# A change to a kernel

A Trainium2 kernel in Tile. Each change is traced through the code before it is run; then its result is given, and at the end why.

## The inputs

From the reference program:

~~~python
D_MODEL = 2048
BATCH = 1
SEQ = 256
DEPTH = 1
MLA_HEADS = 8
MLA_Q_RANK = 512
MLA_KV_RANK = 512
MLA_NOPE_DIM = 128
MLA_ROPE_DIM = 64
MLA_V_DIM = 128
MLA_WIDTH = MLA_HEADS * MLA_V_DIM
MLA_IN = MLA_Q_RANK + MLA_KV_RANK + MLA_ROPE_DIM
ROPE_THETA = 10000.0
Q_BLOCK = 128
RWKV_HEAD = 64
RWKV_HEADS = 16
RWKV_WIDTH = RWKV_HEADS * RWKV_HEAD
DECAY_RANK = 96
ICLR_RANK = 96
RWKV_SIZES = [RWKV_WIDTH, RWKV_WIDTH, RWKV_WIDTH, DECAY_RANK, DECAY_RANK, ICLR_RANK, ICLR_RANK]
RWKV_IN = sum(RWKV_SIZES)
GN_EPS = 64e-5
NORM_EPS = 1e-6
IN_SIZES = [MLA_IN, RWKV_IN, MLA_WIDTH, RWKV_WIDTH, D_MODEL, D_MODEL]
D_IN = sum(IN_SIZES)
kernel_name = "hybrid_mla_rwkv7_gated_encoder_block"
_first_inputs = setup_inputs
_narrow_inputs = setup_inputs
~~~

The reference program's inputs, by name, type and shape:

~~~text
x: float32 [1, 256, 2048]
g_pre: float32 [2048]
w_in: float32 [2048, 10688]
mla_q_norm: float32 [512]
mla_wq_b: float32 [512, 1536]
mla_kv_norm: float32 [512]
mla_wkv_b: float32 [512, 2048]
rwkv_mu: float32 [3456]
rwkv_w0_f: float32 [1024]
rwkv_w2_f: float32 [96, 1024]
rwkv_w0_b: float32 [1024]
rwkv_w2_b: float32 [96, 1024]
rwkv_a0_f: float32 [1024]
rwkv_a2_f: float32 [96, 1024]
rwkv_a0_b: float32 [1024]
rwkv_a2_b: float32 [96, 1024]
rwkv_k_k: float32 [1024]
rwkv_k_a: float32 [1024]
rwkv_r_k: float32 [16, 64]
rwkv_gn_g: float32 [1024]
rwkv_gn_b: float32 [1024]
w_br_mla: float32 [1024, 2048]
w_br_rwkv: float32 [1024, 2048]
w_out: float32 [2048, 2048]
g_post: float32 [2048]
~~~

## The kernel

This version passes the check below. Parts that the changes do not touch are left out, as marked.

~~~python
from contextlib import ExitStack
import numpy as np
import concourse.bass as bass
from concourse import mybir
from concourse._compat import with_exitstack
F32 = mybir.dt.float32
F32R = mybir.dt.float32r
AF = mybir.ActivationFunctionType
ALU = mybir.AluOpType
AX = mybir.AxisListType
PSUM = bass.MemoryType.PSUM
S = 256
D = 2048
KT = D // 128
RW0 = 1088
ZM0, ZR0, GM0, GR0 = 4544, 5568, 6592, 8640
KAPPA = float(np.exp(-0.5))
QSCALE = float(192.0 ** -0.5)
V_GPRE, V_QN, V_KVN, V_MU, V_MUL = 0, 16, 20, 24, 48
V_W0F, V_A0F, V_KK, V_KA, V_RK, V_GNG, V_GNB, V_N = 52, 68, 84, 92, 100, 108, 116, 124
SLOT = {'P': 0.03, 'A': 0.06, 'D': 0.08, 'G': 0.1, 'S': 0.1}
S0 = 1.5
GPRE, MIX = 4, [0, 1, 1, 1]
UN = 8
SQ = ['AAAA', 'DDDD']
SC = ['GGAD', 'GGDA']
WLG = [2, 4]
RK = 2
WARM = 12
KEEP, KEEP2 = 6, 9
NQ = 1
NW, NRAW, NSPL = 19, 3, 3
class Streams:
    LAG = {"P": 0.25, "A": 0.12, "D": 0.12, "G": 0.12, "S": 2.0}
    def __init__(self):
        self.free = dict.fromkeys("PADGS", 0.0)
        self.live = []
        self.used = dict.fromkeys("PADGS", 0.0)
        self.table = None
    def add(self, gen, rank, t=0.0):
        s = [gen, rank, t, None]
        self.live.append(s)
        self._next(s, None)
        return s
    def _next(self, s, value):
        try:
            s[3] = s[0].send(value)
        except StopIteration:
            self.live.remove(s)
    @staticmethod
    def where(g):
        n = g.__name__
        while g.gi_yieldfrom is not None:
            n += f":{g.gi_frame.f_lineno}"
            g = g.gi_yieldfrom
        return f"{n}:{g.gi_frame.f_lineno}"
# ... lines 57 to 96 left out
    def __init__(self, tiles):
        self.tiles = list(tiles)
    def take(self, keep=0):
        yield ("W", lambda: len(self.tiles) > keep)
        return self.tiles.pop(0)
    def give(self, *tiles):
        self.tiles.extend(tiles)
def cA(n, aps=0):
    return 0.1 + 0.83e-3 * n + 0.09 * aps
def cD(n):
    return 0.08 + 1.04e-3 * n
def cD2(n):
    return 0.07 + 0.55e-3 * n
def bc(ap, shape):
    return ap.broadcast_to(shape)
# ... lines 112 to 133 left out
):
    nc = tc.nc
    pool = ctx.enter_context(tc.tile_pool(name="sb", bufs=1))
    pps = ctx.enter_context(tc.tile_pool(name="pp", bufs=1, space=PSUM))
    ctx.enter_context(tc.manual_schedule())
    cnt = [0]
    def sb(shape, tag, bufs=1, dt=F32):
        cnt[0] += 1
        return pool.tile(list(shape), dt, tag=tag, bufs=bufs, name=f"{tag}_{cnt[0]}")
    act, dve, pe, gp = nc.scalar, nc.vector, nc.tensor, nc.gpsimd
    def tt(o, a, b, op):
        dve.tensor_tensor(out=o, in0=a, in1=b, op=op)
    def stt(o, a, s, b, op0, op1):
        dve.scalar_tensor_tensor(out=o, in0=a, scalar=s, in1=b, op0=op0, op1=op1)
    def ts(o, a, s1, s2, op0=ALU.mult, op1=ALU.add):
        dve.tensor_scalar(out=o, in0=a, scalar1=s1, scalar2=s2, op0=op0, op1=op1)
# ... lines 150 to 162 left out
    W = Free(works[:-1])
    MB = Free(pps.tile([128, 512], F32, tag=f"m{i}", bufs=1, name=f"m{i}") for i in range(5))
    DB = Free(pps.tile([128, 512], F32, tag=f"d{i}", bufs=1, name=f"d{i}") for i in range(3))
# ... lines 166 to 171 left out
    QP = Free(qpads)
    def w2d(t):
        return t[:, 0:512].rearrange("p (j c) -> p j c", j=2)
    def w4(t):
        return t[:, 0:512].rearrange("p (j q c) -> p j q c", j=2, q=4)
    def w65(t):
        return t.rearrange("p (j q c) -> p j q c", j=2, q=4)
    def p2(t):
        return t.rearrange("p (j c) -> p j c", j=2)
    def col(t, c):
        return t[:, c:c + 1]
    O = Streams()
# ... lines 184 to 198 left out
    def add_task(parts, begin, end, ready=None, again=None):
        t = (len(chunks), len(parts), begin, end, ready, again)
        for p in parts:
            c = Chunk()
            c.load, c.pairs, c.steps = p
            c.t = c.at = 0.0
            chunks.append(c)
        tasks.append(t)
    def dma_stream():
        i = 0
        before = {0: [("x", 0, 1)], 1: [("kr", 0, 2)], 2: [("x", 1, 1)], 3: [("kr", 2, 6), ("x", 2, 2)],
                  5: [("x", 4, 2), ("x", 6, 2)], 6: [("kr", 8, 8)]}
        O.free["S"] = S0
        while True:
            for what, k, n in before.get(i, ()):
                if what == "x":
                    e = yield ("S", 0.73 * n, 0.0)
                    C = slice(256 * k, 256 * (k + n))
# ... lines 217 to 232 left out
    def split_beside(c, raw, p, t):
        n, src, dst, need = p
        yield ("W", lambda: need in have)
        e = yield ("A", cA(n), max(t, have[need]))
        act.copy(dst(c.hi), src(raw))
        e = yield ("G", 0.4, e)
        gp.tensor_tensor(out=dst(c.lo), in0=src(raw), in1=dst(c.hi).bitcast(F32), op=ALU.subtract)
        c.e.append(e)
# ... lines 241 to 267 left out
    def mm_stream():
        n = 0
        while True:
# ... lines 271 to 276 left out
            for i in range(c0, c0 + nch):
                c = chunks[i]
                yield ("W", lambda: done["split"] > i)
                for (cost, fn, *need) in c.steps:
                    if need:
                        yield ("W", lambda: need[0]() is not None)
                        yield ("T", need[0]())
                    yield ("P", cost, max(c.at, need[0]()) if need else c.at)
                    fn(banks, c.hi, c.lo)
                c.end = O.free["P"] + 0.1
                done["mm"] = i + 1
            O.add(end(banks), 1, O.free["P"] + 0.25)
            if again:
                for i in range(c0, c0 + nch):
                    for cost, fn in again[0][i - c0]:
                        yield ("P", cost, 0.0)
                        fn(banks, chunks[i].hi, chunks[i].lo)
                O.add(again[1](banks), 1, O.free["P"] + 0.25)
            n += 1
            done["tasks"] = n
    def plain(n):
        return [(n, lambda t: t[:, 0:n], lambda t: t[:, 0:n])]
    def cm_task(src, nk, xhi, xlo, mt, wd, end, kc=4, load_fn=None, ready=None, kready=None, k_first=0,
# ... lines 300 to 303 left out
        if first_alone:
            k0s[1:1] = [1]
        for i, k0 in enumerate(k0s):
            kc = (k0s + [nk])[i + 1] - k0
            def load(raw, k0=k0, kc=kc):
                if load_fn:
                    load_fn(raw, k0, kc)
                else:
                    nc.sync.dma_start(raw[:, 0:kc * wd].rearrange("p (k c) -> p k c", k=kc), src[:, k0:k0 + kc])
            steps = []
            for k in range(k0, k0 + kc):
                def mm(banks, hi, lo, k=k, k0=k0, kc=kc):
                    hi = hi[:, 0:kc * wd].rearrange("p (k c) -> p k c", k=kc)[:, k - k0]
                    lo = lo[:, 0:kc * wd].rearrange("p (k c) -> p k c", k=kc)[:, k - k0]
                    for i, (c, m) in enumerate(mt):
                        o = p2(banks[i // 2])[0:m, i % 2]
                        last = k == nk - 1 and (i % 2 == 1 or i == len(mt) - 1)
                        pe.matmul(o, hi[:, c:c + m], xhi(k), start=k == k_first and i % 2 == 0, stop=False)
                        pe.matmul(o, hi[:, c:c + m], xlo(k), start=False, stop=False)
                        pe.matmul(o, lo[:, c:c + m], xhi(k), start=False, stop=last)
                steps.append((len(mt) * 3 * 0.109, mm) + (((lambda k=k: kready(k)),) if kready else ()))
            parts.append((load, list(pairs(k0, kc)) if pairs else plain(kc * wd), steps))
        def take():
            b = []
            for _ in range(nb):
                b.append((yield from DB.take()))
            return b
        add_task(parts, begin or take, end, ready)
    HX = (lambda k: hhi[:, k]), (lambda k: hlo[:, k])
    PAIR = [(0, 128), (128, 128)]
    def in_task(c0, end, w=256, mt=PAIR, **kw):
        cm_task(w_in_v[:, :, c0:c0 + w], KT, *HX, mt, w, end, **kw)
# ... lines 336 to 349 left out
    def two_parts(v, hi, lo, n=512):
        yield ("A", cA(n))
        act.copy(hi, v)
        yield ("D", cD(n))
        tt(lo, v, hi.bitcast(F32), ALU.subtract)
    def take_r(count=2, keep=0):
        n = []
        for _ in range(count):
            n.append(works.index((yield from W.take(keep))))
        return n, [sb([128, 520], f"work{i}", dt=F32R) for i in n]
    def give_r(n):
        for i in n:
            works[i] = sb([128, 520], f"work{i}")
            W.give(works[i])
    have = {}
    def ev_first(b):
        yield ("W", lambda: "R" in have)
        r = have["R"][:, 0:256].rearrange("p (o c) -> p o c", o=1)
        have["part"] = []
        for p, m in zip(b, (96, 128)):
            t = yield from W.take()
            yield ("D", cD(512))
            tt(w2d(t)[0:m], p2(p)[0:m], bc(r[0:m], [m, 2, 256]), ALU.mult)
            DB.give(p)
            have["part"].append(t)
        W.give(have["R"])
    def ev_second(b):
        yield ("W", lambda: len(have.get("part", ())) == 2)
        for p, m, t, B in zip(b, (96, 128), have["part"], (DB, MB)):
            yield ("D", cD(512))
            tt(w2d(t)[0:m], w2d(t)[0:m], p2(p)[0:m], ALU.add)
            B.give(p)
        yield from ev_wd(have["part"][0])
        yield from ev_ad(have["part"][1])
    def ev_wd(b):
        t_ = yield from W.take()
        t = w2d(t_)[0:96]
        yield from mix(w2d(b), 96, V_MUL, t)
        W.give(b)
        yield ("A", cA(512), None, "exp")
        act.activation(t, t, AF.Tanh)
        yield from two_parts(t, *tw)
        W.give(t_)
        have["twd"] = True
    def ev_ad(b):
# ... lines 395 to 402 left out
        R = slice(96, 128)
# ... lines 404 to 412 left out
        for i in range(4):
            yield ("A", cA(256))
            act.copy(kr[32 * i:32 * i + 32], t[:, i % 2])
        W.give(s_, t_)
        have["kr"] = True
    def rwkv_tasks(Q, **kw):
        for n, nm in ((1, "k"), (0, "r"), (2, "v")):
            def end(b, n=n, nm=nm):
                t = yield from W.take(KEEP)
                yield from mix(p2(b[0]), 128, V_MU + 8 * n + 2 * Q, w2d(t))
                DB.give(*b)
                have[nm, Q] = t
            in_task(RW0 + 1024 * n + 256 * Q, end, **kw)
    def ev_z(b, o):
        z = p2(b[0])
        t = yield from W.take()
        yield ("A", cA(512), None, "exp")
        act.activation(w2d(t), z, AF.Tanh, scale=0.5)
        yield ("D", cD(512))
        stt(o, w2d(t), 1.0, z, ALU.add, ALU.mult)
        W.give(t)
        DB.give(*b)
    def z_task(c0, key):
        def end(b):
            t = yield from W.take(KEEP)
            yield from ev_z(b, w2d(t))
            have[key] = t
        in_task(c0, end)
    def gate_mla_task(g):
        def end(b):
            yield ("A", cA(512), None, "exp")
            act.activation(m16[:, 2 * g:2 * g + 2], p2(b[0]), AF.Tanh, scale=0.5)
            DB.give(*b)
        in_task(GM0 + 256 * g, end)
    def low_rank_task(c0, key):
        def end(b):
            t = yield from W.take(KEEP)
            yield ("A", cA(512))
            act.copy(w2d(t), p2(b[0]))
            DB.give(*b)
            have[key] = t
        in_task(c0, end)
    def rotate(p, o):
        s = yield from W.take(1)
        t = yield from W.take(1)
        for i in range(4):
            yield ("A", cA(256))
            act.copy(s[32 * i:32 * i + 32, 0:256], p[32 * (i ^ 1):32 * (i ^ 1) + 32])
        yield ("D", cD(256))
        tt(t[:, 0:256], p, rope[:, 0], ALU.mult)
# ... lines 463 to 467 left out
    def rsqrt(xv, y, s, n=512):
        yield ("A", cA(n), None, "rsqrt")
        act.activation(y, xv, AF.Abs_reciprocal_sqrt)
        yield ("A", cA(n))
        act.activation(s, y, AF.Square)
        yield ("D", cD(n))
        tt(s, xv, s, ALU.mult)
        yield ("A", cA(n))
        act.activation(s, s, AF.Copy, bias=1.5, scale=-0.5)
    def head_sums(v, m):
        n, (hi, lo) = yield from take_r()
        yield from two_parts(v, w2d(hi), w2d(lo))
        yield ("P", 0.44)
        for j in range(2):
            pe.matmul(p2(m)[:, j], bdr, w2d(hi)[:, j], start=j == 0, stop=False)
            pe.matmul(p2(m)[:, j], bdr, w2d(lo)[:, j], start=False, stop=j == 1)
        give_r(n)
    R64 = (slice(0, 64), slice(64, 128))
    Hs, B1, B2 = slice(64, 128), slice(64, 96), slice(96, 128)
    class Quad:
        pass
    quads = [Quad() for _ in range(4)]
    for q_ in quads:
        q_.ar = [None, None]
        q_.pc = [None, None]
        q_.front = 0
        q_.done = q_.w2 = q_.w2_free = q_.u8_free = False
        q_.kds, q_.bon, q_.kb, q_.arp = [], None, None, None
    def front_k(Q):
        z = quads[Q]
        yield ("W", lambda: ("k", Q) in have and (Q == 0 or quads[Q - 1].u8_free))
        k = w2d(have["k", Q])
        a = yield from W.take()
# ... lines 501 to 505 left out
        yield from head_sums(av, m)
        b = yield from W.take()
        c = yield from W.take()
        yield ("D", cD(512))
        ts(av, p2(m), 1e-24, 0.0, ALU.max, ALU.add)
        MB.give(m)
        yield from rsqrt(av, w2d(b), w2d(c))
        yield ("D", cD(512))
        tt(w2d(c), w2d(b), w2d(c), ALU.mult)
        for j in range(2):
            yield ("D", cD(256))
            stt(av[:, j], k[:, j], col(vd, V_KK + 2 * Q + j), w2d(c)[:, j], ALU.mult, ALU.mult)
        W.give(b, c)
        z.nkk = a
        have["nkk", Q] = True
    def front_v(Q):
        z = quads[Q]
        yield ("W", lambda: ("v", Q) in have and (Q == 0 or quads[Q - 1].done))
        v = w2d(have["v", Q])
        r_ = yield from W.take()
        vr = w2d(r_)
        yield ("A", cA(512))
        act.copy(vr, v[:, :, ::-1])
        z.uv = []
        for q in range(0, 4, 2):
            m = yield from MB.take()
            mv = m.rearrange("p (a c) -> p a c", a=4)
            e = yield ("P", 0.45)
            for d, vs in ((0, v), (1, vr)):
                for j in range(2):
                    pe.transpose(mv[:, d * 2 + j], vs[:, j, q * 64:q * 64 + 128], ident)
            for R in R64:
                u = sb([128, 8, 64], "uv", 4)
                gp.memset(u[64:128], 0.0)
                yield ("A", cA(512), e)
                act.copy(u[0:64].rearrange("p a c -> p (a c)"), m[R])
                z.uv.append(u)
            MB.give(m)
        W.give(r_)
        z.front += 1
    def front_d(Q, d):
        z = quads[Q]
        yield ("W", lambda: done["split"] >= 4 * d + 5 if Q == 0 else quads[Q - 1].u8_free)
        if d == 1:
            yield ("W", lambda: ("nkk", Q) in have)
        rv = (lambda t: t) if d == 0 else (lambda t: t[:, :, ::-1])
        v4 = lambda t: t.rearrange("p j (q c) -> p j q c", c=64)
        fl = lambda t: t[:, 0:520]
        raw = krw[d] if Q == 0 else (yield from W.take())
        e = yield ("G", 2.1, O.free["P"] if Q == 0 else None)
        for i, w in enumerate(((w2_f, a2_f), (w2_b, a2_b))[d]):
            gp.dma_start(w2d(raw)[0:96, i], w[:, 256 * Q:256 * Q + 256])
        yield ("W", lambda: "tad" in have and "twd" in have)
        yield ("T", e + 3.0)
        n, (hi, lo) = yield from take_r()
        yield from two_parts(w2d(raw)[0:96], w2d(hi)[0:96], w2d(lo)[0:96])
        W.give(raw)
        th = yield from W.take()
        tha = yield from W.take()
        for i, (t, src, bcol) in enumerate(((th, tw, V_W0F + 8 * d), (tha, ta, V_A0F + 8 * d))):
            m = yield from MB.take()
            yield ("P", 0.66)
            for j in range(2):
                J = slice(128 * j, 128 * j + 128)
                wh, wl = w2d(hi)[0:96, i, J], w2d(lo)[0:96, i, J]
                pe.matmul(p2(m)[:, j], wh, src[0][:, d], start=j == 0, stop=False)
                pe.matmul(p2(m)[:, j], wh, src[1][:, d], start=False, stop=False)
# ... lines 573 to 578 left out
        lw = yield from W.take()
        gp.memset(w65(lw)[:, :, :, 0:1], 0.0)
        yield ("A", cA(512))
        act.activation(w65(lw)[:, :, :, 1:65], v4(rv(w2d(th))), AF.Copy, bias=-0.5 * KAPPA, scale=-0.5 * KAPPA)
        yield ("D", cD(520))
        dve.tensor_tensor_scan(out=fl(th), data0=scanm, data1=fl(lw), initial=0.0, op0=ALU.mult, op1=ALU.add)
        P, c = lw, th
        yield ("A", cA(520), None, "exp")
# ... lines 587 to 591 left out
        yield ("A", cA(8))
        act.copy(pc, w65(P)[:, :, :, 64:65])
        z.pc[d] = pc
        kd = w2d(th)
# ... lines 596 to 605 left out
        if d == 0:
            z.kb = sb([128, 2, 2, 4, 128], "u8")
        yield ("W", lambda: getattr(z, "kb", None) is not None)
        kb = z.kb[:, d]
        yield ("D", cD(512))
        tt(kb[:, :, :, 0:64], v4(rv(kd)), w4(pi), ALU.mult)
        yield ("D", cD(512))
        stt(kb[:, :, :, 64:128], v4(rv(w2d(tha))), -0.5, w4(pi), ALU.mult, ALU.mult)
        W.give(tha, pi)
        if d == 0:
            z.arp = sb([128, 2, 2, 4, 128], "ar", 2)
        yield ("W", lambda: getattr(z, "arp", None) is not None)
        ar = z.ar[d] = z.arp[:, d]
        yield ("D", cD(512))
        tt(ar[:, :, :, 0:64], v4(rv(nkk)), w65(P)[:, :, :, 0:64], ALU.mult)
        yield ("W", lambda: ("r", Q) in have)
        yield ("D", cD(512))
        tt(ar[:, :, :, 64:128], v4(rv(w2d(have["r", Q]))), w65(P)[:, :, :, 1:65], ALU.mult)
        W.give(lw)
        z.kds = getattr(z, "kds", []) + [th]
        z.front += 1
        have["front", Q, d] = True
    def bonus(Q):
        z = quads[Q]
        yield ("W", lambda: len(getattr(z, "kds", [])) == 2 and ("v", Q) in have)
        W.give(z.nkk)
        a, b = (w2d(t) for t in z.kds)
# ... lines 633 to 635 left out
        tt(a, a, b, ALU.add)
        W.give(z.kds[1])
        for j in range(2):
            yield ("D", cD(256))
            stt(a[:, j], a[:, j], col(vec, V_RK + 2 * Q + j), w2d(r)[:, j], ALU.mult, ALU.mult)
        W.give(r)
        m = yield from MB.take()
        yield from head_sums(a, m)
        yield ("W", lambda: z.front == 3)
        yield ("D", cD(512))
        tt(a, w2d(v), p2(m), ALU.mult)
        MB.give(m)
        W.give(v)
        z.bon = z.kds[0]
    def chunks_of(Q):
        z = quads[Q]
        yield ("W", lambda: z.front == 3 and (Q == 0 or quads[Q - 1].done))
        G = sb([128, 8, 4, 128], "g16")
        BKT = sb([128, 4, 4, 128], "b8")
        left = [0]
        def ev_gram(m, st):
            yield ("D", cD(512))
            tt(G[:, st], m.rearrange("p (q c) -> p q c", q=4), bc(mask.rearrange("p (o c) -> p o c", o=1), [128, 4, 128]),
               ALU.mult)
            MB.give(m)
            left[0] -= 1
        def ev_bkt(m, dj):
            yield ("A", cA(512))
            act.copy(BKT[:, dj].rearrange("p q c -> p (q c)"), m)
            MB.give(m)
            left[0] -= 1
        for d in range(2):
            for j in range(2):
                for h in range(2):
                    m = yield from MB.take()
                    pg = m.rearrange("p (q c) -> p q c", q=4)
                    e = yield ("P", 0.87)
                    for q in range(4):
                        pe.matmul(pg[:, q], z.kb[R64[h], d, j, q], z.ar[d][R64[h], j, q], start=q == 0, stop=q == 3)
                    left[0] += 1
                    O.add(ev_gram(m, d * 4 + j * 2 + h), 0, e)
                m = yield from MB.take()
                e = yield ("P", 0.6)
                for q in range(4):
                    pe.transpose(m[:, q * 128:q * 128 + 128], z.kb[:, d, j, q], ident)
                left[0] += 1
                O.add(ev_bkt(m, d * 2 + j), 0, e)
        yield ("W", lambda: left[0] == 0)
        yield ("T", max(O.free["D"], O.free["A"]))
        Gu = G.rearrange("p s q c -> p (s q) c")
        u8 = sb([128, 2, 32, 32], "u8")
        Ai, tm = u8[:, 0], u8[:, 1]
        tmp = sb([128, 256], "tmp")
        Af = Ai.rearrange("p t s -> p (t s)")
        yield ("D", 2.3)
        dve.transpose(out=Af[B1], in_=Gu[B1, :, 0:32].rearrange("p u t -> p t u"))
        dve.transpose(out=Af[B2], in_=Gu[B2, :, 32:64].rearrange("p u t -> p t u"))
        Lo = slice(0, 64)
        Tc = tm.rearrange("p t s -> p (t s)")[:, 0:512].rearrange("p (t i) -> p t i", i=16)
        Ae = Ai.rearrange("p t (i o) -> p t o i", o=2)
        yield ("A", cA(1024))
        act.copy(Af[Lo], Af[Hs])
        e1 = yield ("D", cD2(512), O.free["D"])
        dve.tensor_copy(Tc[Hs], Ae[Hs, :, 1])
        e0 = yield ("A", cA(512))
        act.copy(Tc[Lo], Ae[Lo, :, 0])
        yield ("T", max(e0, e1))
        for j in range(1, 31):
            n, w = 31 - j, (j + 1) // 2
            o = tmp[:, 0:n * w].rearrange("p (a b) -> p a b", b=w)
            yield ("D", cD(n * w) + 0.02)
            tt(o, bc(Ai[:, j + 1:32, j:j + 1], [128, n, w]), bc(Tc[:, j:j + 1, 0:w], [128, n, w]), ALU.mult)
            yield ("D", cD(n * w) + 0.02)
            tt(Tc[:, j + 1:32, 0:w], Tc[:, j + 1:32, 0:w], o, ALU.add)
        e0 = yield ("A", cA(512))
        act.copy(Ae[Hs, :, 0], Tc[Lo])
        e1 = yield ("D", cD2(512), O.free["D"])
        dve.tensor_copy(Ae[Hs, :, 1], Tc[Hs])
        yield ("T", max(e0, e1))
        yield ("D", 0.1)
        dve.memset(Af[Hs, ::33], 1.0)
        yield ("D", 1.14)
        dve.transpose(out=tm[B1].rearrange("p u s -> p s u"), in_=Ai[B1].rearrange("p t s -> p s t"))
        yield ("D", 1.14)
        dve.transpose(out=Gu[B1, :, 0:32].rearrange("p u t -> p t u"), in_=Ai[B1])
        yield ("D", 1.14)
        dve.transpose(out=Gu[B2, :, 32:64].rearrange("p u t -> p t u"), in_=Ai[B2])
        for step in range(2):
            ms = []
            for hh in range(2):
                m = yield from MB.take()
                pm = m.rearrange("p (u c) -> p u c", u=16)
                e = yield ("P", 0.42)
                for i in range(16):
                    u = hh * 16 + i
                    if step == 0:
                        pe.matmul(pm[B2, i], Gu[B1, u, 32:64], tm[B1, u], start=i == 0, stop=i == 15,
                                  tile_position=(64, 96))
                    else:
                        pe.matmul(pm[B1, i], tm[B2, u], Gu[B2, u, 32:64], start=i == 0, stop=i == 15,
                                  tile_position=(96, 64))
                ms.append((m, pm, e))
            for hh, (m, pm, e) in enumerate(ms):
                U = slice(hh * 16, hh * 16 + 16)
                yield ("A", cA(512), e)
                if step == 0:
                    act.copy(tm[B2, U], pm[B2])
                else:
                    act.copy(Gu[B1, U, 32:64], pm[B1])
                MB.give(m)
        z.u8_free = True
        Z = None
        y0 = yr[:, 2 * Q:2 * Q + 2]
        y1_ = yield from W.take()
        y1 = w2d(y1_)
        rhs_ = yield from W.take()
        rhs = rhs_[:, 0:512].rearrange("p (h a c) -> p h a c", h=2, a=4)
        def ev_y(m, q):
            py = m[:, 0:256].rearrange("p (a c) -> p a c", a=4)
            yield ("A", cA(128))
            act.copy(y0[:, :, q * 64:q * 64 + 64], py[:, 0:2])
            yield ("A", cA(128))
            act.copy(y1[:, :, ::-1][:, :, q * 64:q * 64 + 64], py[:, 2:4])
            MB.give(m)
            left[0] -= 1
        for q in range(4):
            uv = z.uv[q]
            ms = []
            for h in range(2):
                m = yield from MB.take()
                ms.append((m, m[:, 0:256].rearrange("p (a c) -> p a c", a=4)))
            e = yield ("P", 0.8 if q else 0.4)
            for h, (m, pr) in enumerate(ms):
                for dj in range(4):
                    st = dj * 2 + h
                    pe.matmul(pr[Hs, dj], G[:, st, q, 0:64], uv[:, st], start=dj == 0, stop=(dj == 3 and q == 0))
            if q:
                for h, (m, pr) in enumerate(ms):
                    for dj in range(4):
                        pe.matmul(pr[Hs, dj], z.ar[dj // 2][R64[h], dj % 2, q, 0:64], Z[R64[h], dj], start=False,
                                  stop=dj == 3)
            (m0, p0), (m1, p1) = ms
            e0 = yield ("A", cA(256), e)
            act.copy(rhs[Hs, 0], p0[Hs])
            e1 = yield ("D", cD(256), e)
            dve.tensor_copy(rhs[Hs, 1], p1[Hs])
            e = yield ("P", 0.4, max(e0, e1))
            for i, (m, pu) in enumerate(ms):
                for a in range(4):
                    st = 4 * i + a
                    pe.matmul(pu[Hs, a], G[Hs, st, q, 0:64], rhs[Hs, st % 2, st // 2], start=a == 0, stop=a == 3)
            e1 = yield ("A", cA(256), e)
            act.copy(uv[Hs, 0:4], p0[Hs])
            e2 = yield ("D", cD(256), e)
            dve.tensor_copy(uv[Hs, 4:8], p1[Hs])
            MB.give(m0, m1)
            eu = max(e1, e2)
            ez = eu
            Zn = Z
            m = yield from MB.take()
            m2 = (yield from MB.take()) if q < 3 else None
            py = m[:, 0:256].rearrange("p (a c) -> p a c", a=4)
            cost = 1.28 if q else 0.64
            e = yield ("P", cost + (0.62 if q < 3 else 0.0), eu)
            if q < 3:
                Zn = sb([128, 4, 64], "z", 2)
                pz = m2[:, 0:256].rearrange("p (a c) -> p a c", a=4)
                for st in range(8):
                    dj, h = st // 2, st % 2
                    pe.matmul(pz[R64[h], dj], BKT[:, dj, q, h * 64:h * 64 + 64], uv[:, st], start=(st < 2), stop=(st >= 6))
            for st in range(8):
                dj, h = st // 2, st % 2
                if q:
                    pe.matmul(py[R64[h], dj], Z[R64[h], dj], z.ar[dj // 2][R64[h], dj % 2, q, 64:128], start=(st < 2),
                              stop=False)
                pe.matmul(py[R64[h], dj], uv[:, st], G[:, st, q, 64:128], start=(st < 2 and q == 0), stop=(st >= 6))
            left[0] += 1
            O.add(ev_y(m, q), 0, e)
            if q < 3:
                if q:
                    zp = sb([128, 4, 64], "tmp")
                    yield ("D", cD(256), e - cost)
                    tt(zp, pz, Z, ALU.add)
                else:
                    zp = pz
                ez = yield ("D", 2 * cD(128), None if q else e - cost)
                for d in range(2):
                    tt(Zn[:, 2 * d:2 * d + 2], zp[:, 2 * d:2 * d + 2], bc(z.pc[d][:, :, q], [128, 2, 64]), ALU.mult)
                MB.give(m2)
            Z = Zn
            yield ("T", ez)
        W.give(rhs_)
        yield ("W", lambda: left[0] == 0)
        z.done = True
        yield ("D", cD(512))
        tt(y0, y0, y1, ALU.add)
        y = y0
        m = yield from MB.take()
        yield from head_sums(y, m)
        yield ("D", cD(512))
        stt(y, p2(m), -1.0 / 64, y, ALU.mult, ALU.add)
        yield ("A", cA(512))
        act.activation(y1, y, AF.Square)
        yield from head_sums(y1, m)
        yield ("A", cA(512))
        act.activation(y1, p2(m), AF.Identity, bias=epsg, scale=1.0 / 64)
        MB.give(m)
        b_ = yield from W.take()
        c_ = yield from W.take()
        yield from rsqrt(y1, w2d(b_), w2d(c_))
# ... lines 846 to 862 left out
    def norm_split(keys, gcol, tag, name):
        yield ("W", lambda: all(k in have for k in keys) and quads[3].u8_free)
        a = [have.pop(k) for k in keys]
        r_ = yield from W.take()
# ... lines 867 to 890 left out
        if tag == "b8":
            yield ("W", lambda: quads[3].done)
        hl = sb([128, 2, 4, 256], tag, {"b8": 1, "ar": 2}[tag], F32R)
        for g in range(2):
            yield ("A", cA(512))
            act.copy(hl[:, 0, 2 * g:2 * g + 2], w2d(a[g]))
            e = yield ("D", cD(512))
            tt(hl[:, 1, 2 * g:2 * g + 2], w2d(a[g]), hl[:, 0, 2 * g:2 * g + 2].bitcast(F32), ALU.subtract)
# ... lines 899 to 901 left out
    def wkv_task(g):
        wkv_v = wkv_b.rearrange("(k p) c -> p k c", p=128)
        def begin():
            if g == 0:
                yield ("W", lambda: quads[3].done and len(MB.tiles) > 1)
                DB.give(MB.tiles.pop())
                att["kT"] = sb([128, 2, 8, 256], "g16", dt=F32R)
                att["kr"] = sb([128, 256], "tmp", dt=F32R), sb([128, 256], "z", 2, F32R)
                yield ("W", lambda: "kr" in have)
                yield from two_parts(kr, *att["kr"], n=256)
            a = yield from DB.take()
            b = yield from DB.take()
            return a, b
        parts = []
        for k0 in range(0, 4, 2):
            def load(raw, k0=k0):
                nc.sync.dma_start(raw.rearrange("p (k c) -> p k c", k=2), wkv_v[:, k0:k0 + 2, 512 * g:512 * g + 512])
            steps = []
            for k in range(k0, k0 + 2):
                def mm(banks, hi, lo, k=k, k0=k0):
# ... lines 922 to 924 left out
                    for i in range(2):
                        wh, wl = hi[:, i * 256:i * 256 + 128], lo[:, i * 256:i * 256 + 128]
                        pe.matmul(pk[:, i], wh, kvhl[:, 0, k], start=(k == 0 and i == 0), stop=False)
                        pe.matmul(pk[:, i], wh, kvhl[:, 1, k], start=False, stop=False)
                        pe.matmul(pk[:, i], wl, kvhl[:, 0, k], start=False, stop=(k == 3 and i == 1))
                    vh, vl = (t.rearrange("p (i c) -> p i c", i=2)[:, :, 128:256] for t in (hi, lo))
                    for t in range(2):
                        T = slice(t * 128, t * 128 + 128)
                        o = pv[:, t].rearrange("p (i c) -> p i c", i=2)
                        pe.matmul(o, kvhl[:, 0, k, T], vh, start=(k == 0 and t == 0), stop=False)
                        pe.matmul(o, kvhl[:, 0, k, T], vl, start=False, stop=False)
                        pe.matmul(o, kvhl[:, 1, k, T], vh, start=False, stop=(k == 3 and t == 1))
                steps.append((12 * 0.109, mm))
            parts.append((load, plain(1024), steps))
        def end(b):
            yield from two_parts(p2(b[0]), *(att["kT"][:, i, 2 * g:2 * g + 2] for i in range(2)))
            att["v", g] = sb([128, 2, 256], ("tw0", "tw1", "ta0", "ta1")[g])
            yield ("A", cA(512))
            act.copy(att["v", g], p2(b[1]))
            DB.give(*b)
            have["kv", g] = True
        add_task(parts, begin, end, lambda: have["kvhl"][1] if "kvhl" in have else None)
    def wq_task(g):
        wq_v = wq_b.rearrange("(k p) (h c) -> p k h c", p=128, c=192)
        def begin():
            a = yield from DB.take()
            b = yield from DB.take()
            return a, b
        parts = []
        for k0 in range(0, 4, 2):
            def load(raw, k0=k0):
                nc.sync.dma_start(raw[:, 0:768].rearrange("p (k h c) -> p k h c", k=2, h=2),
                                  wq_v[:, k0:k0 + 2, 2 * g:2 * g + 2])
            pairs = []
            for (a, b, w) in ((0, 0, 128), (256, 128, 64)):
                pairs.append((4 * w,
                              lambda t, b=b, w=w: t[:, 0:768].rearrange("p (k h c) -> p k h c", k=2, h=2)[:, :, :, b:b + w],
                              lambda t, a=a, w=w: t[:, 0:768].rearrange("p (k c) -> p k c", k=2)[:, :, a:a + 2 * w]
                              .rearrange("p k (h c) -> p k h c", h=2)))
            steps = []
            for k in range(k0, k0 + 2):
                def mm(banks, hi, lo, k=k, k0=k0):
                    qhl = have["qhl"][0]
                    hi, lo = (t[:, 0:768].rearrange("p (k c) -> p k c", k=2)[:, k - k0] for t in (hi, lo))
                    pn, pr = p2(banks[0]), p2(banks[1])
                    for i, o in ((0, pn[:, 0]), (1, pn[:, 1]), (2, pr[:, 0])):
                        wh, wl = hi[:, i * 128:i * 128 + 128], lo[:, i * 128:i * 128 + 128]
                        pe.matmul(o, wh, qhl[:, 0, k], start=(k == 0 and i != 1), stop=False)
                        pe.matmul(o, wh, qhl[:, 1, k], start=False, stop=False)
                        pe.matmul(o, wl, qhl[:, 0, k], start=False, stop=(k == 3 and i != 0))
                steps.append((9 * 0.109, mm))
            parts.append((load, pairs, steps))
        def end(b):
            held, (qh, ql, qr) = yield from take_r(3, 1)
# ... lines 979 to 982 left out
            for i in range(2):
                yield ("A", cA(256))
                act.copy(w2d(qr)[R64[i], i], qro[R64[i], 0:256])
                yield ("D", cD(256))
                tt(w2d(qr)[R64[1 - i], i], qro[R64[i], 0:256], w2d(qr)[R64[i], i].bitcast(F32), ALU.subtract)
            W.give(qro)
            have["q", g] = (held, qh, ql, qr)
# ... lines 990 to 995 left out
    def half_split(src, hi, lo, n):
        yield ("A", cA(n))
        act.activation(hi, src, AF.Copy, scale=0.5)
        yield ("D", cD(n))
        stt(lo, src, 0.5, hi.bitcast(F32), ALU.mult, ALU.subtract)
    ymt, yrt = {}, {}
    def head(g, i):
        hd = 2 * g + i
        R = R64[i]
# ... lines 1005 to 1010 left out
        for t in range(2):
            T = slice(t * 128, t * 128 + 128)
# ... lines 1013 to 1021 left out
            yield ("D", cD(256))
            dve.tensor_reduce(out=mx[:, 0:1], in_=sc, axis=AX.X, op=ALU.max)
            yield ("D", 0.1)
            ts(mx[:, 1:2], mx[:, 0:1], -QSCALE, 0.0)
# ... lines 1026 to 1030 left out
            yield ("D", 0.1)
            dve.reciprocal(mx[:, 3:4], mx[:, 2:3])
            yield ("D", cD2(256))
            ts(e, e, mx[:, 3:4], 0.0)
# ... lines 1035 to 1038 left out
            yield ("A", cA(256))
            act.copy(pTv[:, :, T], p2(m)[:, :, 0:128])
            MB.give(m)
            W.give(e_)
# ... lines 1043 to 1054 left out
        if att["left", g] == 0:
            W.give(zs)
            give_r(held)
            if "ymh" not in att:
                att["ymh"] = sb([128, 8, 256], "ar", 2, F32R)
            n = works.index((yield from W.take()))
            lo = att["yml", g] = w2d(sb([128, 520], f"work{n}", dt=F32R))
# ... lines 1062 to 1064 left out
    def branch_task(w, g, hi, lo, end, ready):
        wv = w.rearrange("(k p) c -> p k c", p=128)
        cm_task(wv[:, :, 256 * g:256 * g + 256], 8, hi, lo, PAIR, 256, end, ready=ready)
    def um_task(g):
        def end(b):
            o = m16[:, 2 * g:2 * g + 2]
            yield ("D", cD(512))
            stt(o, o, 1.0, p2(b[0]), ALU.add, ALU.mult)
            DB.give(*b)
            have["um"] = g
        branch_task(w_br_mla, g, lambda k: att["ymh"][:, k], lambda k: att["yml", k // 2][:, k % 2], end,
                    lambda: have["ym", 3] if all(("ym", i) in have for i in range(4)) else None)
# ... lines 1077 to 1079 left out
        def places():
            return [n for n, free in (("u8", room["u8"] and quads[3].u8_free), ("uv", room["uv"] and quads[3].done),
                                      ("work", len(W.tiles) > KEEP2)) if free]
# ... lines 1083 to 1090 left out
                    t = sb([128, 2, 256], "uv", 4)
# ... lines 1092 to 1116 left out
        def end(b):
            o = th2[g]
            G2 = slice(2 * g, 2 * g + 2)
            yield ("D", cD(512))
            stt(o, o, 1.0, p2(b[0]), ALU.add, ALU.mult)
            DB.give(*b)
            yield ("D", cD(512))
            tt(o, o, m16[:, G2], ALU.add)
            yield from half_split(o, hhi[:, G2], hlo[:, G2], 512)
            have["merged"] = g
            have["merged_t"] = O.free["D"]
        branch_task(w_br_rwkv, g, lambda k: have["yr"][0][:, k], lambda k: have["yr"][1][:, k], end,
                    lambda: have["yr"][2] if "yr" in have else None)
    def out_task(n, wo_v=w_out.rearrange("(k p) c -> p k c", p=128)):
        N = slice(512 * n, 512 * n + 512)
        def begin():
            if n == 0:
                fin["og"] = sb([128, 2, D], "m16")
                fin["sst"] = sb([128, 2, 4], "sst")
                DB.give(*MB.tiles)
                MB.tiles.clear()
            a = yield from DB.take()
            b = yield from DB.take()
            return a, b
        parts, more = [], []
        for k0 in range(0, KT, 2):
            def load(raw, k0=k0):
                nc.sync.dma_start(raw.rearrange("p (k c) -> p k c", k=2), wo_v[:, k0:k0 + 2, N])
            steps = [], []
            for k in range(k0, k0 + 2):
                def mm(banks, hi, lo, t, k=k, k0=k0):
                    hi, lo = half(hi, k - k0), half(lo, k - k0)
                    T = slice(128 * t, 128 * t + 128)
                    pe.matmul(banks[t], hhi[:, k, T], hi, start=k == 0, stop=False)
                    pe.matmul(banks[t], hhi[:, k, T], lo, start=False, stop=False)
                    pe.matmul(banks[t], hlo[:, k, T], hi, start=False, stop=k == KT - 1)
# ... lines 1153 to 1157 left out
        def half(t, i):
            return t[i] if isinstance(t, list) else t[:, 512 * i:512 * i + 512]
        def square(b, t):
            j_ = yield from W.take()
            e = yield ("A", cA(512, 1))
            act.activation(j_[:, 0:512], b[t], AF.Square, accum_out=fin["sst"][:, t, n:n + 1])
            W.give(j_)
            return e
        def gain(b, t):
            yield ("D", cD(512))
            tt(fin["og"][:, t, N], b[t], fin["gpb"][:, N], ALU.mult)
            DB.give(b[t])
        def end(b):
            for t in range(2):
                yield from square(b, t)
                yield from gain(b, t)
            fin["left"] -= 2
            if n == 2:
                yield ("W", lambda: done["split"] == len(chunks))
                yield ("A", 0.1, None, "sqrt")
                act.activation(rs, ss, AF.Sqrt)
        def finish(b, t):
# ... lines 1180 to 1191 left out
            for i, (c, w) in enumerate(((0, 512), (512, 512), (1024, 512), (1536, 256), (1792, 256))):
                M = slice(c, c + w)
# ... lines 1194 to 1197 left out
        def take(i):
            if i == 4:
                t = [sb([128, 512], "uv", 4, F32R) for _ in range(4)]
                return t[0:2], t[2:4]
            t = sb([128, 2, 1024], ("ar", "ar", "u8", "b8")[i], (2, 2, 1, 1)[i], F32R)
            return t[:, 0], t[:, 1]
# ... lines 1204 to 1208 left out
    def start():
# ... lines 1210 to 1214 left out
        def warm():
            m = yield from MB.take()
            for i in range(WARM):
                yield ("P", 0.43, 1.1)
                pe.matmul(m[:, 0:128], ones, ones, start=i == 0, stop=i == WARM - 1)
            MB.give(m)
        O.add(warm(), 9)
        def row(t):
            e = []
            for i in range(4):
                X = xt[:, t, 512 * i:512 * i + 512]
# ... lines 1226 to 1240 left out
            for i in [*range(UN // 4, 4), *range(UN // 4)]:
                X = xt[:, t, 512 * i:512 * i + 512]
# ... lines 1243 to 1246 left out
                else:
                    on, eng, cost = {"D": ("D", dve, cD2(512)), "G": ("G", gp, 0.8)}[SC[t][i]]
                    have["x", t, i] = yield (on, cost, have["rs", t])
                    eng.tensor_scalar(out=X, in0=X, scalar1=rs[:, t:t + 1], scalar2=0.0, op0=ALU.mult, op1=ALU.add)
        def ev_h(kp, m, e0, name):
            for j in range(2):
                k = 2 * kp + j
                e = yield ("A", cA(256, 1), e0)
                act.activation(hhi[:, k], p2(m)[:, j], AF.Copy, scale=col(vec, k))
                yield ("D", cD(256), e)
                stt(hlo[:, k], p2(m)[:, j], col(vec, k), hhi[:, k].bitcast(F32), ALU.mult, ALU.subtract)
                have[name, k] = O.free["D"] + 0.1
            MB.give(m)
        def turn(kp, t, m, name):
            at = ("xl", kp) if name == "xl" else ("x", t, kp // 2)
            yield ("W", lambda: at in have)
            e = yield ("P", 0.24, have[at])
            for j in range(2):
                k = 2 * kp + j
                pe.transpose(p2(m)[:, j, t * 128:t * 128 + 128], xt[:, t, k * 128:(k + 1) * 128], ident)
            return e
        def turned(kps, src, name):
            for kp in kps:
                if src == "x" and kp < UN // 2:
                    yield ("W", lambda: done["mm"] > UN // 2)
                m = yield from MB.take()
                for t in range(2):
                    e = yield from turn(kp, t, m, src)
                O.add(ev_h(kp, m, e, name), 0, e)
# ... lines 1276 to 1306 left out
    def load_first(raw, k0, n):
        nc.sync.dma_start(raw[:, 0:384 * n].rearrange("p (k c) -> p k c", k=n),
                          w_in_v[:, k0:k0 + n, RW0 + 3072:RW0 + 3456])
    def pairs_first(k0, n):
        kr0 = 64 * (k0 % 8)
        yield (384 * n, lambda t: t[:, 0:384 * n].rearrange("p (g c) -> p g c", c=96),
               lambda t: t[:, 0:512 * n].rearrange("p (g c) -> p g c", c=128)[:, :, 0:96])
        yield (64 * n, lambda t: krw[k0 // 8][:, kr0:kr0 + 64 * n].rearrange("p (k o c) -> p k o c", k=n, o=2),
               lambda t: t[:, 0:512 * n].rearrange("p (k o c) -> p k o c", k=n, o=4)[:, :, 2:4, 96:128],
               ("kr", 0 if k0 < 2 else 2 if k0 < 8 else 8))
    def begin_second():
        a = yield from DB.take()
        b = yield from MB.take()
        return a, b
    LORA = [(0, 96), (128, 96), (256, 128), (384, 128)]
# ... lines 1322 to 1395 left out
def _vecs(i):
    def cols(a, n=128):
        return np.asarray(a).reshape(-1, n).T
    mu = np.asarray(i["rwkv_mu"])
    mul = np.zeros((128, 4), np.float32)
    mul[:96] = cols(mu[3072:], 96)
    return np.ascontiguousarray(np.concatenate([
        np.eye(128, dtype=np.float32), cols(i["g_pre"]), cols(i["mla_q_norm"]), cols(i["mla_kv_norm"]), cols(mu[:3072]), mul,
        cols(i["rwkv_w0_f"]), cols(i["rwkv_w0_b"]), cols(i["rwkv_a0_f"]), cols(i["rwkv_a0_b"]),
        cols(i["rwkv_k_k"]), cols(i["rwkv_k_a"]), cols(np.asarray(i["rwkv_r_k"]).reshape(-1)),
        cols(i["rwkv_gn_g"]), cols(i["rwkv_gn_b"])], 1))
_INS = ["x", "w_in", "mla_wq_b", "mla_wkv_b", "rwkv_w2_f", "rwkv_w2_b", "rwkv_a2_f", "rwkv_a2_b",
        "w_br_mla", "w_br_rwkv", "w_out", "g_post"]
_OUTS = [((1, 256, 2048), "float32")]
def _arrays(inputs):
    arrays = {n: np.ascontiguousarray(inputs[n]) for n in _INS}
    arrays["vecs"] = _vecs(inputs)
    arrays.update(_constants())
    return arrays
def kernel(**inputs):
# ... lines 1416 to 1421 left out
    for name, a in _arrays(inputs).items():
        arrays[f"in_{name}_dram"] = a
        args.append(nc.dram_tensor(f"in_{name}_dram", a.shape, _mybir.dt.from_np(a.dtype), kind="ExternalInput").ap())
    for i, (shape, dtype) in enumerate(_OUTS):
        dt = _mybir.dt.from_np(np.dtype(dtype))
        args.append(nc.dram_tensor(f"out_{i}_dram", shape, dt, kind="ExternalOutput").ap())
# ... lines 1428 to 1432 left out
~~~

## The check

Each version is built for the chip and then run in the instruction-level simulator with its race detector on. The run must end, and the outputs must be finite and agree with the reference within bounds. A version can fail by a data race, a semaphore race, a deadlock, NaN or inf, wrong values, a read of memory that it has not written, or a refusal by the build. The simulator fills memory that was never written with NaN and refuses most reads of bytes that still belong to an earlier tile. Tile gives a tile its slot at its first write; tiles of one tag take their slots in the order in which the code first writes them, while other ready work may be reordered; a deadlock over slots is found when the kernel is built.

## Change 1, to the kernel above

~~~diff
--- before.py
+++ after.py
@@ -536,7 +536,6 @@
                     pe.transpose(mv[:, d * 2 + j], vs[:, j, q * 64:q * 64 + 128], ident)
             for R in R64:
                 u = sb([128, 8, 64], "uv", 4)
-                gp.memset(u[64:128], 0.0)
                 yield ("A", cA(512), e)
                 act.copy(u[0:64].rearrange("p a c -> p (a c)"), m[R])
                 z.uv.append(u)
@@ -666,12 +665,15 @@
             left[0] -= 1
         for d in range(2):
             for j in range(2):
+                ms = []
                 for h in range(2):
-                    m = yield from MB.take()
-                    pg = m.rearrange("p (q c) -> p q c", q=4)
-                    e = yield ("P", 0.87)
-                    for q in range(4):
-                        pe.matmul(pg[:, q], z.kb[R64[h], d, j, q], z.ar[d][R64[h], j, q], start=q == 0, stop=q == 3)
+                    ms.append((yield from MB.take()))
+                e = yield ("P", 1.2)
+                for q in range(4):
+                    for h, m in enumerate(ms):
+                        pe.matmul(m[:, q * 128:q * 128 + 128], z.kb[R64[h], d, j, q], z.ar[d][R64[h], j, q],
+                                  start=q == 0, stop=q == 3)
+                for h, m in enumerate(ms):
                     left[0] += 1
                     O.add(ev_gram(m, d * 4 + j * 2 + h), 0, e)
                 m = yield from MB.take()
@@ -760,43 +762,45 @@
             left[0] -= 1
         for q in range(4):
             uv = z.uv[q]
-            ms = []
-            for h in range(2):
-                m = yield from MB.take()
-                ms.append((m, m[:, 0:256].rearrange("p (a c) -> p a c", a=4)))
-            e = yield ("P", 0.8 if q else 0.4)
-            for h, (m, pr) in enumerate(ms):
+            mu = yield from MB.take()
+            pu = mu[:, 0:256].rearrange("p (a c) -> p a c", a=4)
+            m = yield from MB.take()
+            py = m[:, 0:256].rearrange("p (a c) -> p a c", a=4)
+            e = yield ("P", 1.6 if q else 0.7)
+            for dj in range(4):
+                for h in range(2):
+                    pe.matmul(pu[R64[h], dj], G[R64[0], 2 * dj + h, q, 0:64], uv[R64[0], 2 * dj + h], start=dj == 0,
+                              stop=(dj == 3 and q == 0))
+            if q:
                 for dj in range(4):
-                    st = dj * 2 + h
-                    pe.matmul(pr[Hs, dj], G[:, st, q, 0:64], uv[:, st], start=dj == 0, stop=(dj == 3 and q == 0))
-            if q:
-                for h, (m, pr) in enumerate(ms):
-                    for dj in range(4):
-                        pe.matmul(pr[Hs, dj], z.ar[dj // 2][R64[h], dj % 2, q, 0:64], Z[R64[h], dj], start=False,
+                    for h in range(2):
+                        pe.matmul(pu[R64[h], dj], z.ar[dj // 2][R64[h], dj % 2, q, 0:64], Z[R64[h], dj], start=False,
                                   stop=dj == 3)
-            (m0, p0), (m1, p1) = ms
+                for dj in range(4):
+                    for h in range(2):
+                        pe.matmul(py[R64[h], dj], Z[R64[h], dj], z.ar[dj // 2][R64[h], dj % 2, q, 64:128],
+                                  start=dj == 0, stop=False)
+                e -= 0.47
             e0 = yield ("A", cA(256), e)
-            act.copy(rhs[Hs, 0], p0[Hs])
+            act.copy(rhs[Hs, 0], pu[R64[0]])
             e1 = yield ("D", cD(256), e)
-            dve.tensor_copy(rhs[Hs, 1], p1[Hs])
-            e = yield ("P", 0.4, max(e0, e1))
-            for i, (m, pu) in enumerate(ms):
-                for a in range(4):
+            dve.tensor_copy(rhs[Hs, 1], pu[Hs])
+            e = yield ("P", 0.7, max(e0, e1))
+            for a in range(4):
+                for i in range(2):
                     st = 4 * i + a
-                    pe.matmul(pu[Hs, a], G[Hs, st, q, 0:64], rhs[Hs, st % 2, st // 2], start=a == 0, stop=a == 3)
+                    pe.matmul(pu[R64[i], a], G[Hs, st, q, 0:64], rhs[Hs, st % 2, st // 2], start=a == 0, stop=a == 3)
             e1 = yield ("A", cA(256), e)
-            act.copy(uv[Hs, 0:4], p0[Hs])
+            act.copy(uv[Hs, 0:4], pu[R64[0]])
             e2 = yield ("D", cD(256), e)
-            dve.tensor_copy(uv[Hs, 4:8], p1[Hs])
-            MB.give(m0, m1)
+            dve.tensor_copy(uv[Hs, 4:8], pu[Hs])
+            MB.give(mu)
             eu = max(e1, e2)
             ez = eu
             Zn = Z
-            m = yield from MB.take()
             m2 = (yield from MB.take()) if q < 3 else None
-            py = m[:, 0:256].rearrange("p (a c) -> p a c", a=4)
-            cost = 1.28 if q else 0.64
-            e = yield ("P", cost + (0.62 if q < 3 else 0.0), eu)
+            cost = 0.5
+            e = yield ("P", 0.2 + cost + (0.5 if q < 3 else 0.0), eu)
             if q < 3:
                 Zn = sb([128, 4, 64], "z", 2)
                 pz = m2[:, 0:256].rearrange("p (a c) -> p a c", a=4)
@@ -805,9 +809,6 @@
                     pe.matmul(pz[R64[h], dj], BKT[:, dj, q, h * 64:h * 64 + 64], uv[:, st], start=(st < 2), stop=(st >= 6))
             for st in range(8):
                 dj, h = st // 2, st % 2
-                if q:
-                    pe.matmul(py[R64[h], dj], Z[R64[h], dj], z.ar[dj // 2][R64[h], dj % 2, q, 64:128], start=(st < 2),
-                              stop=False)
                 pe.matmul(py[R64[h], dj], uv[:, st], G[:, st, q, 64:128], start=(st < 2 and q == 0), stop=(st >= 6))
             left[0] += 1
             O.add(ev_y(m, q), 0, e)
~~~

### Trace

1. The hunks, in order.
- H1, `front_v`: drops `gp.memset(u[64:128], 0.0)` on each `uv` tile (tag "uv", 4 slots, [128, 8, 64]).
- H2, gram: takes two MB banks at once and interleaves the `h` matmuls per `q`, one bank per `h`.
- H3a: the two banks `ms` become one bank `mu` (`pu`, [128, 4, 64]); head h goes to partitions `R64[h]`; the first matmuls contract over `R64[0]` only.
- H3b: `m` (`py`) is taken early and the `Z`·`ar` matmuls into `py` move up.
- H3c: `rhs` and `uv[Hs]` copies read `pu[R64[0]]` on ScalarE and `pu[Hs]` on VectorE; the second matmul group writes `pu[R64[i], a]`.
- H4: removes the old `Z`·`ar` matmul from the last loop. The remaining edits are costs.

2. H1. Is `uv[64:128]` read before it is written? `act.copy(u[0:64]...)` writes the lower half. The first group now reads `uv[R64[0], 2 * dj + h]`, partitions 0-63 only. The upper half is written by `act.copy(uv[Hs, 0:4], ...)` and `dve.tensor_copy(uv[Hs, 4:8], ...)`, all 8 streams. The full reads `uv[:, st]` in the `pz` and `py` matmuls come after those two copies. The old product over rows 64-127 was against zeros, so the shorter contraction gives the same sum. The slot is now given at the `act.copy`, and the order of first writes within the tag stays q = 0..3. No unwritten read remains.

3. H2. For h = 0 the operands sit at partitions 0-63, for h = 1 at 64-127, so these are two row tiles, and each writes its own bank. In each bank `start=q == 0` clears the bits once; q = 1..3 write columns 128-511 with clear bits and overwrite. `st = d * 4 + j * 2 + h` is unchanged. MB holds 5 banks, and `ev_gram` returns each without taking another, so two at once cannot stall for good.

4. H3a, flags. At q = 0, dj = 0: h = 0 starts on partitions 0-63 (quadrants 0-1), h = 1 starts on 64-127 (quadrants 2-3). The Trainium skill, "PSUM — Partial Sum Buffer", states that a first matmul clears bits only in the bank × quadrants it writes. So h = 1 leaves the bits of h = 0 alone. dj = 1..3 overwrite columns 64-255. For q = 1..3 the `ar`·`Z` group has `start=False` and adds onto set bits. Shapes: lhsT [64, 64], rhs [64, 64], output 64 partitions × 64 columns. The values are right.

5. H3a, row tiles in bank `mu`. For q ≥ 1 the TensorE sequence is as follows.
- Group one ends with (dj 3, h 0): row tile 0, quadrants 0-1, then (dj 3, h 1): row tile 0, quadrants 2-3, columns 192-255.
- Group two begins with (dj 0, h 0): row tile 0, quadrants 0-1, then (dj 0, h 1): operands at `R64[1]`, row tile 64, quadrants 2-3, columns 0-63.

So quadrants 2-3 of `mu` are written from row tile 0 and, two instructions later, from row tile 64, with no other engine between. The same page states that two TensorE writes from different row tiles of one tiling mode into one bank × quadrant collide, whichever columns they write. Matmuls complete in program order, but those on different tiles overlap in time.

6. Did the passing code have this pair? There `G[:, st, q, 0:64]` contracted 128 rows, a 128×64 tile, followed by 64-row tiles, and each `h` had its own bank. The 64-row writes into one bank therefore came from a single row tile. Now both groups are 64×64 tiles. One matmul lies between the pair, on tile (0, 0), which is the tile of (dj 3, h 0). It follows that matmul on the array, but nothing printed makes it wait for (dj 3, h 1) on tile (0, 64) to end. Queue order is all that Tile gives two TensorE instructions. Also within group two, h = 0 (row 0) and h = 1 (row 64) now alternate into one bank, on disjoint quadrants. The passing loop had that form in `py[R64[h], dj]` with `Z[R64[h], dj]`, and the page's measured rule separates quadrants. The pair on quadrants 2-3 is not closed by any line. It first occurs at Q = 0, q = 1 and recurs at q = 1, 2, 3 of every quad.

7. H3b. For q ≥ 1, `start=dj == 0` opens both halves of `py`; h = 0 is row 0 into quadrants 0-1 and h = 1 is row 64 into quadrants 2-3, so each quadrant has one row tile. It reads `Z` from the previous trip, as before, since `Z = Zn` is set at the end of the trip. The last loop uses `start=(st < 2 and q == 0)`: it opens the group at q = 0 and adds for q ≥ 1. Those matmuls wait on the `uv[Hs]` copies, which orders them well after the early group. `m` and `mu` are distinct banks.

8. H3c, the copies. `act.copy(rhs[Hs, 0], pu[R64[0]])` reads PSUM partitions 0-63 and writes SBUF 64-127. ScalarE reads `m[R]` into `u[0:64]` across halves in `front_v`, and the page gives ScalarE PSUM reads of any aligned dtype; both starts are quadrant starts. ScalarE reads quadrants 0-1 while VectorE reads quadrants 2-3 of the same bank; these are different quadrants, and Tile serialises two engines on one bank of a tile in any case. `rhs[Hs, h, dj]` still holds stream `2 * dj + h`.

9. H3c, second group. Operands `G[Hs, ...]` and `rhs[Hs, ...]` are all row tile 64. At a = 0, i = 0 reads `rhs[Hs, 0, 0]` and i = 1 (st = 4) reads `rhs[Hs, 0, 2]`. Both overwrite `pu`, so Tile holds each behind the copy that read those bytes. `start=a == 0` clears each half once, and a = 1..3 overwrite. i = 0 gives streams 0-3 in the lower half, copied to `uv[Hs, 0:4]`; i = 1 gives 4-7, copied to `uv[Hs, 4:8]`. The mapping matches the old one.

10. Banks. Each trip holds `mu` and `m`, gives `mu`, then takes `m2`; `ev_y` returns `m`. The peak is two plus one pending, within 5. Any later reuse of the bank of `mu` is ordered after the two copies out of it. The scheduler `run` is left out; nothing is assumed of `e -= 0.47` beyond timing.

11. Weighing. Values, first writes, shapes and bank counts all close. The open item is step 6: quadrants 2-3 of `mu` written from row tile 0 and row tile 64 with only queue order and one other matmul between them, a pattern new in this version. It recurs on every q ≥ 1. It could go unreported if the intervening matmul is counted as an order between the pair. The forecast is a PSUM bank conflict at Q = 0, q = 1, with a pass as the next most likely result.

Verdict before the run: it fails with a data race (chance of passing: 40 in 100).

### Result

The version failed with a data race.

~~~text
PsumBankConflict: PSUM bank conflict (core 0): PE WRITE(m1_106) and the earlier PE WRITE(m1_106) both use PSUM bank 1, partitions 64-95, and nothing orders them: the earlier instruction is PE instruction #1500 and engine PE is only synchronized with PE instructions through #1474. PSUM collision: two Tensor Engine matmuls from different row tiles (stationary operands at SBUF partitions 0 and 64, tiling mode 64x64) write the same PSUM bank quadrant (partitions 64-127 and 64-127) without ordering. The PE array runs different row tiles of one tiling mode concurrently; on trn2 this is NRT error 1004 (PSUM_COLLISION) at 4 or more fp32 columns per matmul and silently wrong sums at 1-2 columns.
Prior Instruction I-2184 :  PE Matmult out=[dt.float32@m1_106_set+32960:[[512, 64], [1, 64]]] in=[dt.float32@uv_68_1031_set+448:[[512, 64], [1, 64]], dt.float32@g16_75_1281_set+3712:[[4096, 64], [1, 64]]] start_tensor_calc=False stop_tensor_calc=False tile_size=(64, 64) tile_position=(0, 64) 
Current Instruction I-2186 :  PE Matmult out=[dt.float32@m1_106_set+32768:[[512, 64], [1, 64]]] in=[dt.float32@z_87_2135_set+16384:[[256, 64], [1, 64]], dt.float32@ar_71_1071_set+131200:[[2048, 64], [1, 64]]] start_tensor_calc=False stop_tensor_calc=False tile_size=(64, 64) tile_position=(64, 64) 
~~~

## Trying a fix

Step 6 found this pair. I-2184 is group one's (dj 3, h 1), contracting `uv[R64[0], ...]` on tile (0, 64); I-2186 is group two's (dj 0, h 1) on tile (64, 64). Both write partitions 64-127 of `m1_106`, PE being synchronized only through #1474. Only odd streams need a different row tiling.

~~~diff
--- before.py
+++ after.py
@@ -537,4 +537,5 @@
             for R in R64:
                 u = sb([128, 8, 64], "uv", 4)
+                gp.memset(u[64:128, 1::2], 0.0)
                 yield ("A", cA(512), e)
                 act.copy(u[0:64].rearrange("p a c -> p (a c)"), m[R])
@@ -770,5 +771,6 @@
             for dj in range(4):
                 for h in range(2):
-                    pe.matmul(pu[R64[h], dj], G[R64[0], 2 * dj + h, q, 0:64], uv[R64[0], 2 * dj + h], start=dj == 0,
+                    K = slice(0, 64 + 64 * h)
+                    pe.matmul(pu[R64[h], dj], G[K, 2 * dj + h, q, 0:64], uv[K, 2 * dj + h], start=dj == 0,
                               stop=(dj == 3 and q == 0))
             if q:
~~~

Odd streams again contract 128 rows, so the pair on partitions 64-127 becomes a 128x64 tile followed by a 64x64 tile, which the passing kernel also had. The restored memset zeroes exactly the upper rows they read. Even streams stay on row tile 0 in both groups. No bank is added. The element new to `pu` is the alternation of tile sizes over disjoint quadrants; a hidden fault in the early `py` group is the smaller risk. Chance of passing: 86 in 100.

The patched version passed the check.

The run confirms that the reported pair is gone and that nothing else failed behind it; it was not run on a chip. The patch cures the fault without adding a bank or a wait between the two matmuls; the odd streams' first matmuls do wait for the `memset` again. It gives up part of the change: odd streams contract 128 rows again and the `memset` returns for them, at q = 0 too, where no `z.ar` group follows. No run tested H2 or H3b alone.

## Why change 1 failed

Two row tiles of one tiling mode must not write one PSUM bank quadrant unordered; the message and the Trainium skill, "PSUM — Partial Sum Buffer", agree on this. Before the change the first group ran as a 128×64 tile and the `z.ar` group as 64×64 tiles, so the two differed in mode. The change made both groups 64×64 tiles, and for h = 1 they sit on row tiles 0 and 64. For two row tiles of one mode at 4 or more fp32 columns, and these matmuls have 64, the page gives error 1004 on the chip.

The trace in hindsight. Steps 5 and 6 decided it: they named the two matmuls and tied the fault to both groups now being 64×64 tiles, first at q = 1. One sentence of step 6 is too wide: in the kernel before the change, for q ≥ 1, the 64-row writes into the bank of h = 0 came from row tile 0 (`z.ar` with `Z`) and later from row tile 64 (`G[Hs, st, q, 0:64]` with `rhs`). The copies into `rhs` ordered those two, so the sentence holds only up to the copies.

The result settles the doubt of step 11: the one matmul between the pair does not count as an order. The alternation of h = 0 and h = 1 on disjoint quadrants, accepted in step 6, stands in the patched version too. Step 6 was not exact in saying that the passing loop had that form: there a 128-row `uv` matmul stood between the `Z` matmuls of h = 0 and h = 1. Steps 3 and 10 relied on the left-out `run` for the return of banks.

To carry over. When a change shortens a contraction below 128 rows or merges two PSUM banks into one, list the row tile, tiling mode and quadrants of each matmul into that bank. Two row tiles of one mode that write one quadrant of one bank need a real wait or an explicit drain between them, since queue order does not separate them.
